# A change to a kernel

A Trainium2 kernel in raw Bass. Each change is traced through the code before it is run; then its result is given, and at the end why.

## The inputs

From the reference program:

~~~python
D_MODEL = 1024
BATCH = 1
SEQ = 1024
DEPTH = 1
DEC_BATCH = 1
DEC_SEQ = 32
PAST_LEN = 1024
CHUNK = 64
EPS = 1e-6
D_CONV = D_MODEL
CONV_W = 3
N_HEADS = 8
HEAD_DIM = 64
V_DIM = 2 * HEAD_DIM
QK_WIDTH = N_HEADS * 2 * HEAD_DIM
ATTN_WIDTH = N_HEADS * V_DIM
ROPE_THETA = 10000.0
Q_BLOCK = 128
IN_SPLITS = [D_CONV, 2 * D_CONV, 3 * D_CONV,
             3 * D_CONV + QK_WIDTH,
             3 * D_CONV + 2 * QK_WIDTH,
             3 * D_CONV + 2 * QK_WIDTH + ATTN_WIDTH]
IN_WIDTH = 3 * D_CONV + 2 * QK_WIDTH + ATTN_WIDTH + 2 * D_MODEL
N_KEYS = 128
N_EXPERTS = N_KEYS * N_KEYS
PEER_HEADS = 8
PEER_TOPK = 16
D_KEY = 256
PEER_BLOCK = 128
kernel_name = 'hybrid_conv_diffattn_peer_stream_step'
_drawn_inputs = setup_inputs
def setup_inputs(seed: int = 0) -> dict:
    key = jax.random.key(seed)
    ks = jax.random.split(key, 24)
    L = DEPTH
    nrm = lambda k, shape, scale: jax.random.normal(k, shape, jnp.float32) * scale
    return {
        'x_prompt': nrm(ks[0], (BATCH, SEQ, D_MODEL), 1.0),
        'x_sample': nrm(ks[1], (DEC_BATCH, DEC_SEQ, D_MODEL), 1.0),
        'cache_k': nrm(ks[2], (L, DEC_BATCH, PAST_LEN, N_HEADS, 2, HEAD_DIM), 1.0),
        'cache_v': nrm(ks[3], (L, DEC_BATCH, PAST_LEN, N_HEADS, V_DIM), 1.0),
        'state_conv': nrm(ks[4], (L, DEC_BATCH, CONV_W - 1, D_CONV), 1.0),
        'norm1_g': 1.0 + nrm(ks[5], (L, D_MODEL), 0.02),
        'w_in': nrm(ks[6], (L, D_MODEL, IN_WIDTH), D_MODEL ** -0.5),
        'b_gate': nrm(ks[7], (L, 2, D_MODEL), 0.02),
        'conv_w': nrm(ks[8], (L, CONV_W, D_CONV), CONV_W ** -0.5),
        'q_norm_g': 1.0 + nrm(ks[9], (L, HEAD_DIM), 0.02),
        'k_norm_g': 1.0 + nrm(ks[10], (L, HEAD_DIM), 0.02),
        'lam_q1': nrm(ks[11], (L, HEAD_DIM), 0.1),
        'lam_k1': nrm(ks[12], (L, HEAD_DIM), 0.1),
        'lam_q2': nrm(ks[13], (L, HEAD_DIM), 0.1),
        'lam_k2': nrm(ks[14], (L, HEAD_DIM), 0.1),
        'subln_g': 1.0 + nrm(ks[15], (L, V_DIM), 0.02),
        'w_conv_out': nrm(ks[16], (L, D_CONV, D_MODEL), D_CONV ** -0.5),
        'w_attn_out': nrm(ks[17], (L, ATTN_WIDTH, D_MODEL), ATTN_WIDTH ** -0.5),
        'w_o': nrm(ks[18], (L, D_MODEL, D_MODEL), D_MODEL ** -0.5),
        'norm2_g': 1.0 + nrm(ks[19], (L, D_MODEL), 0.02),
        'peer_wq': nrm(ks[20], (L, D_MODEL, PEER_HEADS * D_KEY), D_MODEL ** -0.5),
        'peer_q_g': 1.0 + nrm(ks[21], (L, D_KEY), 0.02),
        'peer_subkeys': nrm(ks[22], (L, 2, N_KEYS, D_KEY // 2), (D_KEY // 2) ** -0.5),
        'peer_u': nrm(jax.random.fold_in(ks[23], 0), (L, N_EXPERTS, D_MODEL), D_MODEL ** -0.5),
        'peer_v': nrm(jax.random.fold_in(ks[23], 1), (L, N_EXPERTS, D_MODEL), PEER_HEADS ** -0.5),
    }
def setup_inputs(seed=0):
    import zlib
    import numpy as np
    out = dict(_drawn_inputs(seed))
    spreads = {}
    factors = {'b_gate': 4.938, 'q_norm_g': 3.45, 'subln_g': 9.822, 'norm2_g': 4.022, 'peer_q_g': 11.8}
    for name, (base, spread) in spreads.items():
        noise = np.random.default_rng([zlib.crc32(name.encode()), seed]).standard_normal(out[name].shape)
        drawn = base * np.exp(spread * noise) if base else spread * noise
        out[name] = __import__('jax').numpy.asarray(drawn.astype(out[name].dtype))
    for name, factor in factors.items():
        out[name] = (out[name] * factor).astype(out[name].dtype)
    return out
~~~

## The kernel

This version passes the check below. Parts that the changes do not touch are left out, as marked.

~~~python
from contextlib import ExitStack
import numpy as np
import concourse.bass as bass
from concourse import mybir
F32 = mybir.dt.float32
U32 = mybir.dt.uint32
ALU = mybir.AluOpType
ACT = mybir.ActivationFunctionType
AX = mybir.AxisListType
ds = bass.ds
P = 128
D = 1024
DC = D // P
SEQ, DEC = 1024, 32
ROWS = SEQ + DEC
NT = SEQ // P
PAST = 1024
HEADS = 8
HD = 64
VD = 128
GROUPS = 4
GW = 2 * VD
CHUNK = 64
EPS = 1e-6
# ... lines 25 to 27 left out
PART = ROWS // 3
QCOL, KCOL, VCOL = 3 * D, 4 * D, 5 * D
GACOL, GBCOL = 6 * D, 7 * D
TOPK = 16
NKEYS = 128
PH = 8
PQ = 2048
SLOTS = PH * TOPK
RING = 7
WRING = 5
QUAD = 4
# ... lines 39 to 46 stand in the diff
def hold(eng, sem, value, passed):
    eng.wait_ge(sem, value)
    if not isinstance(value, int):
        eng.sem_inc(passed, 1)
def semaphores(ctx, nc, block, names):
    return {n: ctx.enter_context(nc.semaphore(f"{block}_{n}")) for n in names.split()}
def parts(tensor, first, n, width):
    return tensor[:, first:first + n * width].rearrange("p (n w) -> p n w", n=n)
def group_cols(a, col):
    return a[:, ds(col, GW)].rearrange("(c p) n -> p c n", p=P)
def build_norm1(nc, A, keep):
    with ExitStack() as ctx:
        def sb(name, shape, dt=F32):
            return ctx.enter_context(nc.sbuf_tensor("n1_" + name, shape, dt))
# ... lines 61 to 77 left out
        ps = [ctx.enter_context(nc.psum_tensor(f"n1_ps{b}", [P, 2, 512], F32)) for b in range(2)]
# ... lines 79 to 81 left out
        def _(sp):
# ... lines 83 to 97 left out
            def load(t, b, src):
                hold(sp, s["xn_done"], t + 1, s["passed_sp"])
                sp.dma_start(xt[:rows_of(t), b, :], src).then_inc(x_in[b], 16)
# ... lines 101 to 110 left out
        def _(act):
# ... lines 112 to 116 left out
            def keep_turned(t, b):
                n = rows_of(t)
                hold(act, s["tr_done"], t + 3, s["passed_act"])
                nc.scalar.copy(keep["xnT"][:, 0:4, ds(t * P, n)],
                               ps[b][:, 0, :].rearrange("p (c r) -> p c r", c=4)[:, :, 0:n]).then_inc(s["cpa"], 1)
# ... lines 122 to 131 left out
        def _(pool):
            ident = keep["ident"]
            nc.gpsimd.memset(ident[:], 0.0)
            nc.gpsimd.memset(keep["mhalf"][:], -0.5)
# ... lines 136 to 138 left out
            def rsqrt(t, b):
                hold(pool, s["sq_done"], t + 1, s["passed_pool"])
                nc.gpsimd.tensor_scalar(rr[:, b:b + 1], ss[:, b:b + 1], EPS, None, ALU.add)
                pool.drain()
                nc.gpsimd.tensor_tensor(rr[:, b:b + 1], rr[:, b:b + 1], keep["mhalf"][:, 0:1],
                                        ALU.pow).then_inc(s["r_done"], 1)
# ... lines 145 to 149 left out
        def _(dve):
# ... lines 151 to 158 left out
            def keep_turned(t, b):
                n = rows_of(t)
                hold(dve, s["tr_done"], t + 3, s["passed_dve"])
                nc.vector.tensor_copy(keep["xnT"][:, 4:8, ds(t * P, n)],
                                      ps[b][:, 1, :].rearrange("p (c r) -> p c r", c=4)[:, :, 0:n]).then_inc(s["cpd"], 1)
# ... lines 164 to 171 left out
            for k, (ta, tb) in enumerate(((keep["qa"], keep["qb"]), (keep["ka"], keep["kb"]))):
# ... lines 173 to 180 left out
            nc.vector.tensor_reduce(lamd[:], lamp[:], AX.X, ALU.add).then_inc(s["lam_d"], 1)
# ... lines 182 to 184 left out
            nc.vector.tensor_scalar(keep["neglam"][:], keep["neglam"][:], -LAM0, None, ALU.add)
        @block.tensor
        def _(pe):
            pe.sem_inc(s["tr_done"], 2)
            pe.wait_ge(s["ident_done"], 1)
            def tile(t, b):
# ... lines 191 to 194 left out
                for c in range(DC):
                    o = ps[b][:, c // 4, (c % 4) * P:(c % 4) * P + n]
                    last = nc.tensor.transpose(o, xn[:n, b, c * P:(c + 1) * P], keep["ident"][:n, :n])
                last.then_inc(s["tr_done"], 1)
# ... lines 199 to 202 left out
def build_attention(nc, A, keep):
    NU = 2 * (NT + 1)
    with ExitStack() as ctx:
        def sb(name, shape, dt=F32):
            return ctx.enter_context(nc.sbuf_tensor("at_" + name, shape, dt))
        s = semaphores(ctx, nc, "at", "w_in0 w_in1 w_in2 kc_in vc_in pj_done evq evv sq_done ss_done rr_done "
# ... lines 209 to 250 left out
        S = ctx.enter_context(nc.psum_tensor("at_S", [P, 4, 512], F32))
        B = [ctx.enter_context(nc.psum_tensor(f"at_B{k}", [P, 512], F32)) for k in range(4)]
        T = B[0:2]
        O = [B[2][:, 0:GW], B[2][:, GW:2 * GW]]
        F = B[3]
# ... lines 256 to 271 left out
        def _(sp):
# ... lines 273 to 344 left out
        def _(pe):
            def cached_keys(g):
                pe.wait_ge(s["kc_in"], 16 * (g + 1))
                for m in range(4):
                    pe.wait_ge(s["kct_cp"], 4 * g + m + 1)
                    for k in range(4):
                        last = nc.tensor.transpose(S[:, 2 + m % 2, k * P:(k + 1) * P],
                                                   kc[:, 4 * (m % 2) + k, (m // 2) * P:(m // 2 + 1) * P], ident[:])
                    last.then_inc(s["kct_done"], 1)
            def project(g, u):
# ... lines 355 to 363 left out
                for c in range(DC):
                    last = nc.tensor.matmul(B[u % 4][:n, 0:GW], xnT[:, c, t * P:t * P + n], w[kind][:, c, :],
                                            start=(c == 0), stop=(c == DC - 1))
                last.then_inc(s["pj_done"], 1)
            def turn(g, u):
# ... lines 369 to 372 left out
                for h in range(2):
                    src = qf[:n, u % 4, h * P:(h + 1) * P] if kind == 0 else kf[:n, t, h * P:(h + 1) * P]
                    last = nc.tensor.transpose(S[:, u % 2, h * P:h * P + n], src, ident[:n, :n])
                last.then_inc(s["tr_done"], 1)
            def score(g, i, components=(0, 1)):
                h, t = divmod(i, NT + 1)
                n, nk = rows_of(t), keys(t)
                for c in components:
# ... lines 381 to 391 left out
                    for k, keys_ap in parts:
                        last = nc.tensor.matmul(o[:, k:k + keys_ap.shape[1]], q, keys_ap, start=True, stop=True)
                    last.then_inc(s["sc_done"], 1)
            def turn_weights(g, i):
# ... lines 396 to 402 left out
                for k in range(blocks):
                    m = min(P, nk - k * P)
                    o = T[0][:m, k * DEC:(k + 1) * DEC] if t == NT else T[k // 4][:, (k % 4) * P:(k % 4 + 1) * P]
                    last = nc.tensor.transpose(o, p[:n, i % 2, 0, k * P:k * P + m], ident[:n, :n])
                    if k == min(3, blocks - 1) and t < NT or t == NT and k == blocks - 1:
                        last.then_inc(s["at_a"], 1)
                    elif k == blocks - 1:
                        last.then_inc(s["at_d"], 1)
# ... lines 411 to 414 left out
            def weigh(g, i):
# ... lines 416 to 422 left out
                for k in range(blocks):
# ... lines 424 to 429 left out
                    last = nc.tensor.matmul(O[i % 2][:n, 0:VD], a, v, start=(k == 0), stop=(k == blocks - 1))
                last.then_inc(s["pv_done"], 1)
            def conv_unit(g, i, halfway=None):
# ... lines 433 to 443 left out
                for c in range(DC):
                    if halfway and c == DC // 2:
                        halfway()
                    last = nc.tensor.matmul(F[:, 0:PART], wf[m % 2][:, c, :], xnT[:, c, part * PART:(part + 1) * PART],
                                            start=(c == 0), stop=(c == DC - 1))
                last.then_inc(s["f_done"], 1)
# ... lines 450 to 485 left out
        def _(act):
# ... lines 487 to 507 left out
            def exps(g, i, components=(0, 1)):
                t = i % (NT + 1)
                n, nk = rows_of(t), keys(t)
                for c in components:
                    act.wait_ge(s["mx_done"], 2 * NU * g + 2 * i + c + 1)
                    nc.scalar.activation(p[:n, i % 2, c, 0:nk], scores(c, t, n)[:, 0:nk], ACT.Exp, scale=QKS,
                                         bias=nb[:n, i % 2, c:c + 1],
                                         accum_out=Z[:n, i % 2, c:c + 1]).then_inc(s["ex_done"], 1)
            def keep_weights(g, i):
# ... lines 517 to 519 left out
                if t == NT:
                    last = PAST // P * DEC
                    nc.scalar.copy(aT[:, i % 2, 0:last], T[0][:, 0:last])
                    nc.scalar.copy(aT[:DEC, i % 2, last:cols], T[0][:DEC, last:cols]).then_inc(s["tc_a"], 1)
# ... lines 524 to 544 left out
            with act.Fori(0, GROUPS) as g:
# ... lines 546 to 556 left out
                exps(g, 0)
                for i in range(NU):
                    before_sample = i % (NT + 1) == NT - 1
                    if i + 1 < NU:
                        exps(g, i + 1, (0,) if before_sample else (0, 1))
# ... lines 562 to 565 left out
                    if before_sample:
                        exps(g, i + 1, (1,))
# ... lines 568 to 570 left out
        def _(pool):
            def rsqrt(dst, src, done):
                nc.gpsimd.tensor_scalar(dst, src, EPS, None, ALU.add)
                pool.drain()
                nc.gpsimd.tensor_tensor(dst, dst, keep["mhalf"][:dst.shape[0], 0:dst.shape[1]],
                                        ALU.pow).then_inc(done, 1)
# ... lines 577 to 591 left out
        def _(dve):
            def segs(ap):
                return ap.rearrange("p (a d) -> p a d", d=HD)
            def mean_square(g, u):
                n = rows_of(u % (NT + 1))
                dve.wait_ge(s["sq_done"], NU * g + u + 1)
                nc.vector.tensor_reduce(ss[:n, u % 2, :], segs(sq[:n, u % 2, :]), AX.X, ALU.add).then_inc(s["ss_done"], 1)
            def rotate(g, u):
# ... lines 600 to 602 left out
                ta, tb = ((keep["qa"], keep["qb"]), (keep["ka"], keep["kb"]))[kind]
# ... lines 604 to 622 left out
                nc.vector.tensor_tensor(dst, t1[:n, :], t2[:n, :], ALU.add).then_inc(s["qf_done"], 1)
# ... lines 624 to 636 left out
            def difference(g, i):
# ... lines 638 to 646 left out
                nc.vector.scalar_tensor_tensor(out=p[:n, i % 2, 0, 0:nk], in0=p[:n, i % 2, 0, 0:nk],
                                               scalar=rz[:n, 0:1], in1=p[:n, i % 2, 1, 0:nk],
                                               op0=ALU.mult, op1=ALU.add).then_inc(s["a_done"], 1)
# ... lines 650 to 662 left out
            def conv_step(g, i):
                half, (kind, part) = i // 9, divmod(i % 9, 3)
                cc = g * 2 + half
                if kind == 1:
# ... lines 667 to 670 left out
                    for (zp, up), (_, cp) in zip(part_pieces(F, U[:, 2:], part, 2), part_pieces(F, C, part, 0)):
                        last = nc.vector.tensor_tensor(up, zp, cp, ALU.mult)
                    last.then_inc(s["u_done"], 1)
                elif kind == 2:
                    if part == 0:
# ... lines 676 to 678 left out
                        for j in (1, 2):
                            dve.drain()
                            nc.vector.scalar_tensor_tensor(out=Y[:], in0=U[:, j:j + m], scalar=cw[:, j, ds(cc, 1)],
                                                           in1=Y[:], op0=ALU.mult, op1=ALU.add)
# ... lines 683 to 689 left out
                    for (zp, yp), (_, op) in zip(part_pieces(F, Y, part, 2), part_pieces(F, cvr[:, half, :], part, 0)):
                        last = nc.vector.tensor_tensor(op, zp, yp, ALU.mult)
                    last.then_inc(s["y_done"], 1)
# ... lines 693 to 723 left out
def plan(rb):
    n = BLOCKS[rb][1]
    first, ahead, rate, gap = PLAN[rb]
    at, ends = first * (ahead if first < 0 else rate), []
    def slot_of(at):
        return at / (ahead if at < 0 else rate)
    for j in range(MID):
        if j == 40:
            at += gap * rate
            ends.append(slot_of(at))
            at += gap * rate
        at += 6 * 512 if 32 <= j < 40 else 8 * n + (3 * 256 if j >= 40 else 0)
        ends.append(slot_of(at))
    return ends[:40] + ends[41:], ends[40]
def low_block(keep, slot):
    return keep["low"][:, slot * D:(slot + 1) * D]
def advance(steps, k):
    while steps[0] <= k:
        steps[0] = next(steps[1], SLOTS * (NT + 2))
def started(steps):
    return [next(steps), steps]
def build_tail(nc, A, keep):
    with ExitStack() as ctx:
        def sb(name, shape, dt=F32):
            return ctx.enter_context(nc.sbuf_tensor("tl_" + name, shape, dt))
        s = semaphores(ctx, nc, "tl", "consts gain setup xn_in cv_in o_in x_in x1_out xs_out z_done a_used d_used mix_done "
                       "x_done sq_done se_done r_done xn_done xt_done xtc qt_done sm_done sc_cp sc_out qss_done rq_done "
# ... lines 751 to 753 left out
        landed = [ctx.enter_context(nc.semaphore(f"tl_landed{k}")) for k in range(RING)]
# ... lines 755 to 757 left out
        LAST = NT * SLOTS + DEC
        PASSES = len(BLOCKS)
        ringx = sb("ringx", [P, (RING - 4) * 2 * D])
        ring = [parts(keep["mix"] if k < 4 else ringx, k % 4 * 2 * D, 2, D) for k in range(RING)]
# ... lines 762 to 767 left out
        X = sb("X", [P, 3, D])
# ... lines 769 to 782 left out
        qss = sb("qss", [P, 3 * PH])
        rq = sb("rq", [P, (NT + 1) * PH])
# ... lines 785 to 803 left out
        hg = sb("hg", [P, TOPK])
        hw = sb("hw", [P, TOPK])
        dg = sb("dg", [P, DIAGS, P])
        ps = ctx.enter_context(nc.psum_tensor("tl_ps", [P, 8, 512], F32))
        acc = ps[:, 0:2, :].rearrange("p a b -> p (a b)")
        ident = keep["ident"]
        block = ctx.enter_context(nc.Block())
        def rows_in(ap, t):
            return ap[t * P:t * P + rows_of(t), :]
        def x_rows(t):
# ... lines 814 to 823 stand in the diff
        def _(sp):
            def load_mid(m):
                if m >= WRING:
                    sp.wait_ge(s["z_done"], m - WRING + 1)
                sp.dma_start(low_block(keep, m % WRING), A["wall"][m % MID]).then_inc(l_in[m % WRING], 16)
            def load_merge(rb):
                col, n, _ = BLOCKS[rb]
                if rb:
                    sp.wait_ge(s["z_done"], MID * rb)
                    sp.wait_ge(s["sm_done"], 16 * rb)
                for dst, src, done in ((cvT, "cv_t", "cv_in"), (oT, "o_t", "o_in")):
                    sp.dma_start(dst[:, :, 0:n], A[src].rearrange("(c p) r -> p c r", p=P)[:, :, col:col + n]).then_inc(s[done], 16)
            def load_xn(rb):
                col, n, _ = BLOCKS[rb]
                if rb > 1:
                    sp.wait_ge(s["z_done"], MID * (rb - 1) + 32)
# ... lines 840 to 856 left out
            for rb in range(PASSES):
                tiles = BLOCKS[rb][2]
                for m in range(MID):
                    if m == 45:
                        for i, t in enumerate(tiles):
                            sp.wait_ge(s["x_done"], 3 * rb + i + 1)
                            sp.dma_start(rows_in(A["x1"], t), X[:rows_of(t), i, :]).then_inc(s["x1_out"], 16)
                        for i, t in enumerate(tiles):
                            sp.wait_ge(s["xn_done"], 3 * rb + i + 1)
                            sp.dma_start(rows_in(A["xs"], t), X[:rows_of(t), i, :]).then_inc(s["xs_out"], 16)
                    if rb * MID + m >= WRING:
                        load_mid(rb * MID + m)
                    if rb and m == 2:
                        load_merge(rb)
                    if m == 54 and rb + 1 < PASSES:
# ... lines 872 to 878 left out
        def _(pool):
            nc.gpsimd.memset(ones[:], 1.0)
            nc.gpsimd.memset(ssx[:], 1.0)
            nc.gpsimd.memset(qss[:], 1.0)
# ... lines 883 to 889 left out
                nc.gpsimd.affine_select(out=sel[:], in_=sel[:], compare_op=ALU.not_equal, fill=1.0, base=-DEC * q,
                                        pattern=[[-1, DEC]], channel_multiplier=1)
                pool.drain()
            pool.sem_inc(s["sel_done"], 1)
            def middle(rb):
                ends, turn = plan(rb)
                tiles = BLOCKS[rb][2]
                for i, t in enumerate(tiles):
                    n = rows_of(t)
# ... lines 899 to 916 stand in the diff
                                   A["sc"][t, u % 2 * 2:u % 2 * 2 + 2, :, :].rearrange("q p n -> p q n")).then_inc(sc_in[u % 2], 16)
            def gather(q):
                t, k = divmod(q, SLOTS)
                if k % 64 == 0:
                    pool.wait_ge(s["idx_ready"], 2 * t + k // 64 + 1 if t < NT else NU + 1)
                if q >= RING:
                    if npe(q + 1 - RING) > npe(q - RING):
                        pool.wait_ge(s["used_pe"], npe(q + 1 - RING))
                    else:
                        pool.wait_ge(s["used_dve"], ndve(q + 1 - RING))
# ... lines 927 to 942 stand in the diff
                pe.wait_ge(l_in[b % WRING], 16 * (b // WRING + 1))
            def middle(rb):
                col, n, tiles = BLOCKS[rb]
                base, ab, db = MID * rb, 32 * rb, 16 * rb
                ends, turn = plan(rb)
                src = (xn0 if rb == 0 else xnr, cvT, xn0 if rb == 0 else xnr, oT)
                def small(qb):
# ... lines 950 to 956 stand in the diff
                        at = i * PH + qb // 2
                        nc.tensor.matmul(ps[:, 7, at:at + 1], qsq[:, qb % 3, i * P:(i + 1) * P], ones[:],
                                         start=(qb == 0 and i == 0), stop=(qb % 2 == 1), skip_group_check=True)
                        last = nc.tensor.matmul(ps[:, 4 + i, qb % 4 * P:(qb % 4 + 1) * P], qT[:, qb % 3, i * P:(i + 1) * P],
                                                skT[:, qb % 2, :], start=True, stop=True)
                    last.then_inc(s["sm_done"], 1)
                for j in range(32):
                    cc, k = divmod(j, 4)
                    for c in range(DC):
                        yield ends[j] - (DC - 1 - c) * (ends[1] - ends[0]) / DC
# ... lines 967 to 975 left out
                                pe.wait_ge(s["cv_in" if k == 1 else "o_in"], 16 * (rb + 1))
                            landed_block(base + j)
                        w = low_block(keep, (base + j) % WRING).rearrange("p (c n) -> p c n", c=DC)
                        last = nc.tensor.matmul(ps[:, 2 + k, 0:n], w[:, c, :], src[k][:, c, 0:n], start=(c == 0), stop=(c == DC - 1))
                    last.then_inc(s["z_done"], 1)
                for c in range(DC):
                    for i, t in enumerate(tiles):
                        m = rows_of(t)
                        for h in range(2):
# ... lines 985 to 991 stand in the diff
                                                    low_block(keep, (base + 32 + c) % WRING)[:, h * 512:(h + 1) * 512],
                                                    start=(c == 0), stop=(c == DC - 1))
                    last.then_inc(s["z_done"], 1)
                for i, t in enumerate(tiles):
                    m = rows_of(t)
                    for h in range(2):
                        yield turn + i + h / 2
                        if h == 0:
                            pe.wait_ge(s["xn_done"], 3 * rb + i + 1)
                        for c in range(4 * h, 4 * h + 4):
                            last = nc.tensor.transpose(ps[:, 2 + 2 * i + h, c % 4 * P:c % 4 * P + m], X[:m, i, c * P:(c + 1) * P],
                                                       ident[:m, :m])
                    last.then_inc(s["xt_done"], 1)
                for qb in range(2 * PH):
                    for c in range(DC):
                        yield ends[40 + qb] - (DC - c) * (ends[41] - ends[40]) / (DC + 1)
                        if c == 0:
                            if qb == 0:
                                pe.wait_ge(s["xtc"], 3 * (rb + 1))
                            if qb >= 2:
                                pe.wait_ge(s["a_used"], ab + 16 + qb - 1)
                            landed_block(base + 40 + qb)
                        w = low_block(keep, (base + 40 + qb) % WRING).rearrange("p (c n) -> p c n", c=DC)
                        last = nc.tensor.matmul(ps[:, 2 + qb % 2, 0:n], w[:, c, :], xT[:, c, 0:n], start=(c == 0), stop=(c == DC - 1))
                    last.then_inc(s["z_done"], 1)
                    if qb:
                        yield ends[40 + qb]
                        small(qb - 1)
                yield ends[MID - 1] + 2
                small(2 * PH - 1)
            def weigh(q):
                t, k = divmod(q, SLOTS)
                pe.wait_ge(s["dg_done"], npe(q) + 1)
                if k == 0 and t:
                    pe.wait_ge(s["part_done"], t)
                final = SLOTS - 1 if t < NT else DEC - 1
                for h in range(2):
                    last = nc.tensor.matmul(acc[:, h * 512:(h + 1) * 512], dg[:, npe(q) % DIAGS, :],
# ... lines 1030 to 1038 stand in the diff
                if q >= 0 and not by_dve(q):
                    weigh(q)
            pe.wait_ge(s["sel_done"], 1)
            pe.wait_ge(s["acc_done"], NT + 1)
            for h in range(2):
                last = nc.tensor.matmul(ps[:DEC, 2 + h, :], sel[:], xb[:, 1, h * 512:(h + 1) * 512], start=True, stop=True)
            last.then_inc(s["fin_d"], 1)
        @block.scalar
        def _(act):
            def middle(rb):
                col, n, tiles = BLOCKS[rb]
                base, ab, db = MID * rb, 32 * rb, 16 * rb
                ends, turn = plan(rb)
                def spread(ap):
                    return ap.unsqueeze(1).to_broadcast([P, P // DEC, DEC])
                for cc in range(DC):
                    for k in range(2):
                        yield ends[4 * cc + 2 * k] + 2
# ... lines 1057 to 1061 left out
                        nc.scalar.activation(G[:, k, 0:n], ps[:, 2 + 2 * k, 0:n], ACT.Sigmoid, bias=bg[:, k, cc:cc + 1]).then_inc(s["a_used"], 1)
                for i, t in enumerate(tiles):
                    m = rows_of(t)
                    yield ends[39] + 3 + i
                    if rb and i == 0:
                        act.wait_ge(s["sc_out"], 192 * rb)
# ... lines 1068 to 1071 left out
                for i, t in enumerate(tiles):
                    m = rows_of(t)
                    yield turn + i + 2
                    act.wait_ge(s["xt_done"], 3 * rb + i + 1)
                    for h in range(2):
                        nc.scalar.copy(xT[:, 4 * h:4 * h + 4, i * P:i * P + m],
                                       ps[:, 2 + 2 * i + h, :].rearrange("p (c r) -> p c r", c=4)[:, :, 0:m])
                    act.drain().then_inc(s["xtc"], 1)
                def keep_scores(quad):
                    act.wait_ge(s["sm_done"], 16 * rb + 4 * quad + 4)
                    at = 4 * rb + quad
                    if at:
                        act.wait_ge(s["sc_out"], 48 * at)
                    for i in range(3):
                        nc.scalar.copy(stage[:, i, :], ps[:, 4 + i, :]).then_inc(s["sc_cp"], 1)
                    act.wait_ge(s["sc_cp"], 3 * (at + 1))
                    for i, t in enumerate(tiles):
                        act.dma_start(A["sc"][t, quad], stage[:, i, :]).then_inc(s["sc_out"], 16)
                for qb in range(2 * PH):
                    yield ends[40 + qb] + 2
                    act.wait_ge(s["z_done"], base + 40 + qb + 1)
                    if qb >= 3:
                        act.wait_ge(s["sm_done"], 16 * rb + qb - 2)
                    z = ps[:, 2 + qb % 2, :]
                    full = min(n, 2 * P) if n < 3 * P else n
                    nc.scalar.activation(qsq[:, qb % 3, 0:full], z[:, 0:full], ACT.Square, scale=256 ** -0.5)
                    nc.scalar.copy(qT[:, qb % 3, 0:full], z[:, 0:full])
                    if full < n:
                        nc.scalar.activation(qsq[:, qb % 3, full:].rearrange("p (a b) -> p a b", b=DEC), spread(z[:, full:n]),
                                             ACT.Square, scale=256 ** -0.5)
                        nc.scalar.copy(qT[:, qb % 3, full:].rearrange("p (a b) -> p a b", b=DEC), spread(z[:, full:n]))
                    act.drain().then_inc(s["qt_done"], 1)
                    act.sem_inc(s["a_used"], 1)
                    if qb % 4 == 1 and qb > 4:
                        yield ends[40 + qb] + 3
                        keep_scores(qb // 4 - 1)
                yield ends[MID - 1] + 5
                keep_scores(3)
            def exps():
                for u in range(NU):
                    yield unit_at(u, 12) + 1
                    act.wait_ge(s["gm_done"], u + 1)
                    nc.scalar.activation(best[:], best[:], ACT.Exp).then_inc(s["ge_done"], 1)
# ... lines 1115 to 1129 left out
                    nc.scalar.activation(dg[:, npe(q) % DIAGS, :], ident[:], ACT.Copy, scale=hw[:, j:j + 1]).then_inc(s["dg_done"], 1)
            def load_x1(t):
                act.wait_ge(s["x1_out"], 48 * (t // 3 + 1))
                act.dma_start(xa[:rows_of(t)], rows_in(A["x1"], t)).then_inc(s["xa_in"], 16)
            def load_row(t):
                act.wait_ge(s["xs_out"], 48 * (t // 3 + 1))
                if t < NT:
                    act.dma_start(xb[:, t % 2, :], rows_in(A["xs"], t)).then_inc(s["xb_in"], 16)
                else:
# ... lines 1139 to 1153 stand in the diff
                    load_row(t + 1)
                if k == 8 and t:
                    act.wait_ge(s["acc_done"], t)
                    act.dma_start(A["y_prompt"][0, (t - 1) * P:t * P, :], xa[:]).then_inc(s["y_out"], 16)
                if k == 20 and t:
                    act.wait_ge(s["y_out"], 16 * t)
                    load_x1(t)
                slot(q)
        @block.vector
        def _(dve):
            def head_first(u, h):
                half = u % 2
                if h == 0:
                    dve.wait_ge(sc_in[half], 16 * (u // 2 + 1))
                src = [sch[:, half, 2 * h + c, :] for c in range(2)]
                for c in range(2):
                    nc.vector.max(m16[:, c, 0:8], src[c])
                dve.drain()
                for c in range(2):
                    nc.vector.max_index(itop[:, h, c, 0:8], m16[:, c, 0:8], src[c])
                    nc.vector.match_replace(sw2[:, c, :], m16[:, c, 0:8], src[c], LOW)
                dve.drain()
            def head_second(h):
# ... lines 1177 to 1181 left out
                nc.vector.tensor_tensor(cand[:].rearrange("p (i j) -> p i j", i=TOPK),
                                        m16[:, 0, :].unsqueeze(2).to_broadcast([P, TOPK, TOPK]),
                                        m16[:, 1:2, :].to_broadcast([P, TOPK, TOPK]), ALU.add)
                dve.drain()
            def head_third(h):
                nc.vector.max(best[:, h, 0:8], cand[:])
                dve.drain()
                nc.vector.max_index(pick[:, h, 0:8], best[:, h, 0:8], cand[:])
                nc.vector.match_replace(cand2[:], best[:, h, 0:8], cand[:], LOW)
                dve.drain()
                nc.vector.max(best[:, h, 8:16], cand2[:])
                dve.drain()
                nc.vector.max_index(pick[:, h, 8:16], best[:, h, 8:16], cand2[:])
# ... lines 1195 to 1201 stand in the diff
                nc.vector.tensor_tensor(best[:], best[:], gs[:].unsqueeze(2).to_broadcast([P, 4, TOPK]), ALU.subtract)
                dve.drain()
                nc.vector.tensor_tensor(best[:], best[:], scale.unsqueeze(2).to_broadcast([P, 4, TOPK]),
                                        ALU.mult).then_inc(s["gm_done"], 1)
            def places():
                flat = pick[:].rearrange("p h k -> p (h k)")
                nc.vector.tensor_scalar(pk[:, 0, :], flat, 4, None, ALU.logical_shift_right)
                nc.vector.tensor_scalar(pk[:, 1, :], flat, TOPK - 1, None, ALU.bitwise_and)
                nc.vector.tensor_copy(itf[:], itop[:])
# ... lines 1211 to 1214 left out
            def keys_of(c):
# ... lines 1216 to 1221 left out
                nc.vector.tensor_reduce(e01[:, c], oh[:], AX.X, ALU.add)
                dve.drain()
            def weights_end(u):
                place, slots = u // 2 % 2, slice(u % 2 * 64, u % 2 * 64 + 64)
                nc.vector.scalar_tensor_tensor(out=idx[:, place, slots], in0=e01[:, 0].rearrange("p h k -> p (h k)"),
                                               scalar=float(NKEYS), in1=e01[:, 1].rearrange("p h k -> p (h k)"),
                                               op0=ALU.mult, op1=ALU.add)
                nc.vector.drain().then_inc(s["idx_ready"], 1)
                dve.wait_ge(s["ge_done"], u + 1)
                nc.vector.tensor_reduce(gs[:], best[:], AX.X, ALU.add)
# ... lines 1232 to 1237 left out
            def routing():
                for u in range(NU):
                    for j in range(12):
                        yield unit_at(u, j)
                        if j % 3 == 0:
                            head_first(u, j // 3)
                        elif j % 3 == 1:
                            head_second(j // 3)
                        else:
                            head_third(j // 3)
                    yield unit_at(u, 12)
                    weights_start(u)
                    places()
                    for c in range(2):
                        yield unit_at(u, 13 + c)
                        keys_of(c)
                    yield unit_at(u, 15)
                    weights_end(u)
            def middle(rb):
                col, n, tiles = BLOCKS[rb]
                base, ab, db = MID * rb, 32 * rb, 16 * rb
                ends, turn = plan(rb)
                for cc in range(DC):
                    for k in range(2):
                        yield ends[4 * cc + 2 * k + 1] + 2
                        dve.wait_ge(s["a_used"], ab + 2 * cc + k + 1)
                        dve.wait_ge(s["z_done"], base + 4 * cc + 2 * k + 2)
                        nc.vector.tensor_tensor(M[:, k, 0:n], ps[:, 3 + 2 * k, 0:n], G[:, k, 0:n], ALU.mult).then_inc(s["d_used"], 1)
                    dve.drain()
                    nc.vector.tensor_tensor(mixT[:, cc, 0:n], M[:, 0, 0:n], M[:, 1, 0:n], ALU.add).then_inc(s["mix_done"], 1)
                    dve.drain()
                for i, t in enumerate(tiles):
                    m = rows_of(t)
                    yield ends[39] + 2 + i
                    dve.wait_ge(s["x_in"], 48 * (rb + 1))
                    dve.wait_ge(s["z_done"], base + 40)
                    nc.vector.tensor_tensor(X[:m, i, :], ps[:m, 2 + 2 * i:4 + 2 * i, :].rearrange("p a b -> p (a b)"), X[:m, i, :],
                                            ALU.add).then_inc(s["x_done"], 1)
                for i, t in enumerate(tiles):
                    m = rows_of(t)
                    yield turn - 2 + i / 2
                    dve.wait_ge(s["sq_done"], 3 * rb + i + 1)
                    nc.vector.tensor_scalar(rx[:m, i:i + 1], ssx[:m, i:i + 1], EPS, None, ALU.add).then_inc(s["se_done"], 1)
                for i, t in enumerate(tiles):
                    m = rows_of(t)
                    yield turn - 1 + i
                    if rb == 0 and i == 0:
                        dve.wait_ge(s["gain"], 16)
                    dve.wait_ge(s["r_done"], 3 * rb + i + 1)
# ... lines 1287 to 1295 stand in the diff
                    dve.wait_ge(s["xb_in"], 16 * (t + 1) if t < NT else 16 * (NT + 4))
                dve.wait_ge(landed[q % RING], 16 * (q // RING + 1))
                nc.vector.tensor_tensor_reduce(out=ring[q % RING][:, 0, :], in0=ring[q % RING][:, 0, :], in1=xb[:, t % 2, :],
                                               scale=1.0, scalar=0.0, op0=ALU.mult, op1=ALU.add,
                                               accum_out=hd[:, k % TOPK:k % TOPK + 1]).then_inc(s["dots_done"], 1)
            def add_row(q):
                t, k = divmod(q, SLOTS)
                dve.wait_ge(s["hw_done"], ndve(q) + 1)
                dve.wait_ge(s["xa_in"], 16 * (t + 1))
                if ndve(q):
                    dve.wait_ge(s["used_dve"], ndve(q))
                nc.vector.scalar_tensor_tensor(out=xa[:], in0=ring[q % RING][:, 1, :], scalar=hw[:, k % TOPK:k % TOPK + 1],
                                               in1=xa[:], op0=ALU.mult, op1=ALU.add).then_inc(s["used_dve"], 1)
            def add_part(t):
                dve.wait_ge(s["used_pe"], npe((t + 1) * SLOTS))
                dve.wait_ge(s["xa_in"], 16 * (t + 1))
                if ndve((t + 1) * SLOTS):
                    dve.wait_ge(s["used_dve"], ndve((t + 1) * SLOTS))
                nc.vector.tensor_tensor(xa[:], acc[:, :], xa[:], ALU.add).then_inc(s["part_done"], 1)
                nc.vector.drain().then_inc(s["acc_done"], 1)
            dve.wait_ge(s["consts"], 48)
            for c in range(2):
# ... lines 1318 to 1326 stand in the diff
            for q in range(LAST):
                t, k = divmod(q, SLOTS)
                if q == NT * SLOTS:
                    for p in range(4):
                        quad = slice(p * DEC, (p + 1) * DEC)
                        nc.vector.tensor_copy(idx[quad, 1, 0:DEC], idx[quad, 0, quad])
                        nc.vector.tensor_copy(gw[quad, 1, 0:DEC], gw[quad, 0, quad])
                    nc.vector.drain().then_inc(s["idx_ready"], 1)
                    dve.sem_inc(s["gw_done"], 1)
                dot(q)
                if k == 1 and t:
                    add_part(t - 1)
                for step in steps:
                    advance(step, q)
                if q >= 2 and by_dve(q - 2):
                    add_row(q - 2)
            dve.wait_ge(s["used_pe"], npe(LAST))
# ... lines 1344 to 1347 left out
            nc.vector.tensor_tensor(xb[:DEC, 1, :], ps[:DEC, 2:4, :].rearrange("p a b -> p (a b)"), xa[:DEC, :], ALU.add)
            nc.vector.drain().then_inc(s["acc_done"], 1)
def build(nc, A):
    with ExitStack() as ctx:
        def sb(name, shape, dt=F32):
            return ctx.enter_context(nc.sbuf_tensor(name, shape, dt))
        keep = {"ident": sb("ident", [P, P]), "mhalf": sb("mhalf", [P, 8]), "mix": sb("mix", [P, DC * D]),
                "low": sb("low", [P, DC * D])}
        with ExitStack() as trunk:
            def tsb(name, shape):
                return trunk.enter_context(nc.sbuf_tensor(name, shape, F32))
            keep["xnT"] = tsb("xnT", [P, DC, ROWS])
            for name in ("qa", "qb", "ka", "kb"):
# ... lines 1361 to 1378 left out
def rope_tables():
    half = HD // 2
    inv = np.float32(10000.0) ** (-np.arange(half, dtype=np.float32) / np.float32(half))
# ... lines 1382 to 1389 left out
def laid_out(inputs):
# ... lines 1391 to 1395 left out
    wq = lhs_blocks(np.asarray(inputs["peer_wq"])[0]).reshape(2 * PH, P, D)
# ... lines 1397 to 1401 left out
def program(nc, in_arrays):
# ... lines 1403 to 1405 left out
    for name, (shape, _) in OUTPUTS.items():
# ... lines 1407 to 1414 left out
def kernel(**inputs):
# ... lines 1416 to 1426 left out
    return tuple(np.asarray(got[f"out_{name}"]).reshape(shape) for name, (_, shape) in OUTPUTS.items())
~~~

## The check

Each version is built for the chip and then run in the instruction-level simulator with its race detector on. The run must end, and the outputs must be finite and agree with the reference within bounds. A version can fail by a data race, a semaphore race, a deadlock, NaN or inf, wrong values, a read of memory that it has not written, or a refusal by the build. The simulator fills memory that was never written with NaN and refuses most reads of bytes that still belong to an earlier tile. The race detector takes semaphore waits and drains, with what follows from them, as order. Queue order serves between TensorE's matmuls and transposes, except in the row-tile case below; on another engine it does not order a compute instruction's write after an earlier compute instruction's read, whatever the distance. It also counts as data races, when nothing orders them, two engines on one PSUM bank and 32-partition quadrant, reads included; two matmuls from different row tiles of one tiling mode into one bank and quadrant; and two Pool instructions in which different Q7 cores both read or both write the same 16 partitions, the cores being counted from each operand's start partition. A wait on an engine's compute instruction covers its earlier compute instructions. Most reads of SBUF or PSUM bytes last written under another tensor's name are refused, padding included.

## Change 1, to the kernel above

~~~diff
--- before.py
+++ after.py
@@ -39,8 +39,8 @@
 DIAGS = 4
 BLOCKS = ((0, 3 * P, (0, 1, 2)), (3 * P, 3 * P, (3, 4, 5)), (6 * P, 2 * P + DEC, (6, 7, 8)))
 MID = 56
-START = -20
-PLAN = ((0, 1, 1, 0), (-18, 1600, 700, 7), (262, 1, 420, 7))
+START = -140
+PLAN = ((-133.2, 1600, 1600, 7), (-5, 1600, 700, 7), (262, 1, 420, 7))
 DVE_TO, DVE_EVERY = 256, 4
 def rows_of(t):
     return DEC if isinstance(t, int) and t == NT else P
@@ -814,10 +814,12 @@
             return A["x_sample"][0] if t == NT else A["x_prompt"][0, t * P:(t + 1) * P, :]
         def unit_at(u, j):
             if u == 0:
-                return j - 18
+                return j - 16
             if u < 4:
-                return (1, 42, 84)[u - 1] + 5 * j // 2
+                return (3, 44, 84)[u - 1] + 5 * j // 2
             return (u // 2 - 1) * SLOTS + 3 + u % 2 * 60 + 7 * j // 2
+        def heads(ap, half):
+            return ap.rearrange("p (i h) -> p i h", h=PH)[:, :, 4 * half:4 * half + 4]
         def table(t):
             return t % 2 if t < NT else 1
         @block.sync
@@ -899,18 +901,19 @@
                     yield turn - 1 + i / 2 + RING - 3
                     pool.wait_ge(s["se_done"], 3 * rb + i + 1)
                     nc.gpsimd.tensor_tensor(rx[:n, i:i + 1], rx[:n, i:i + 1], keep["mhalf"][:n, 0:1], ALU.pow).then_inc(s["r_done"], 1)
-                yield ends[MID - 1] + 4 + RING - 3
-                pool.wait_ge(s["qss_done"], rb + 1)
-                for i in range(3):
-                    at = (tiles[0] + i) * PH
-                    last = nc.gpsimd.tensor_tensor(rq[:, at:at + PH], qss[:, i * PH:(i + 1) * PH], keep["mhalf"][:, 0:PH], ALU.pow)
-                last.then_inc(s["rq_done"], 1)
+                for half in range(2):
+                    yield ends[47 + 8 * half] + 4 + RING - 3
+                    pool.wait_ge(s["qss_done"], 2 * rb + half + 1)
+                    for i in range(3):
+                        at, src = (tiles[0] + i) * PH + 4 * half, i * PH + 4 * half
+                        last = nc.gpsimd.tensor_tensor(rq[:, at:at + 4], qss[:, src:src + 4], keep["mhalf"][:, 0:4], ALU.pow)
+                    last.then_inc(s["rq_done"], 1)
             def scores():
                 for u in range(NU):
                     t = u // 2
                     ready = plan(t // 3)[0][MID - 1] + 8 if t >= 3 else -1
-                    yield max(unit_at(u - 2, 16), unit_at(u - 1, 3), ready) + RING if u > 2 else -1
-                    pool.wait_ge(s["sc_out"], 16 * 12 * (t // 3 + 1))
+                    yield max(unit_at(u - 2, 16), unit_at(u - 1, 3), ready) + RING if u > 2 else (-18, -1, -1)[u]
+                    pool.wait_ge(s["sc_out"], 16 * (6 if u == 0 else 12 * (t // 3 + 1)))
                     if u >= 2:
                         pool.wait_ge(s["idx_ready"], u - 1)
                     pool.dma_start(sch[:, u % 2, :, :].rearrange("p (q k) d -> p q (k d)", q=2),
@@ -927,16 +930,14 @@
                 nc.gpsimd.indirect_dma_start(
                     out=ring[q % RING].rearrange("p a d -> p (a d)"), out_offset=None, in_=A["peer_uv"],
                     in_offset=bass.IndirectOffsetOnAxis(ap=idx[:, table(t), k:k + 1], axis=0)).then_inc(landed[q % RING], 16)
-            for _ in middle(0):
-                pass
             loads = started(scores())
-            advance(loads, -1)
-            steps = [started(middle(rb)) for rb in range(1, PASSES)]
-            for q in range(LAST):
+            steps = [started(middle(rb)) for rb in range(PASSES)]
+            for q in range(START, LAST):
                 for step in steps:
                     advance(step, q)
                 advance(loads, q)
-                gather(q)
+                if q >= 0:
+                    gather(q)
         @block.tensor
         def _(pe):
             def landed_block(b):
@@ -950,7 +951,7 @@
                     pe.wait_ge(s["qt_done"], 16 * rb + qb + 1)
                     if qb == 0:
                         pe.wait_ge(s["setup"], 2)
-                        pe.wait_ge(s["rq_done"], rb)
+                        pe.wait_ge(s["rq_done"], 2 * rb)
                     if qb % 4 == 0:
                         pe.wait_ge(s["sc_cp"], 12 * rb + 3 * (qb // 4))
                     for i in range(3):
@@ -985,7 +986,7 @@
                             yield ends[32 + c] - (5 - 2 * i - h) * (ends[33] - ends[32]) / 6
                             if c == 0 and i == 0 and h == 0:
                                 pe.wait_ge(s["mix_done"], DC * (rb + 1))
-                                pe.wait_ge(s["rq_done"], rb)
+                                pe.wait_ge(s["rq_done"], 2 * rb)
                             if i == 0 and h == 0:
                                 landed_block(base + 32 + c)
                             last = nc.tensor.matmul(ps[:m, 2 + 2 * i + h, :], mixT[:, c, i * P:i * P + m],
@@ -1030,9 +1031,7 @@
                                             ring[q % RING][:, 1, h * 512:(h + 1) * 512], start=k == 0,
                                             stop=k == final, skip_group_check=True)
                 last.then_inc(s["used_pe"], 1)
-            for _ in middle(0):
-                pass
-            steps = [started(middle(rb)) for rb in range(1, PASSES)]
+            steps = [started(middle(rb)) for rb in range(PASSES)]
             for q in range(START, LAST):
                 for step in steps:
                     advance(step, q)
@@ -1139,15 +1138,14 @@
                     for q in range(4):
                         act.dma_start(xb[q * DEC:(q + 1) * DEC, t % 2, :], rows_in(A["xs"], t)).then_inc(s["xb_in"], 16)
             act.wait_ge(s["consts"], 48)
-            for _ in middle(0):
-                pass
-            load_row(0)
-            load_x1(0)
-            steps = [started(exps())] + [started(middle(rb)) for rb in range(1, PASSES)]
+            steps = [started(exps())] + [started(middle(rb)) for rb in range(PASSES)]
             for q in range(START, LAST):
                 t, k = divmod(q, SLOTS)
                 for step in steps:
                     advance(step, q)
+                if q == -6:
+                    load_row(0)
+                    load_x1(0)
                 if q < 0:
                     continue
                 if k == 4 and t < NT:
@@ -1195,7 +1193,7 @@
                 dve.drain()
             def weights_start(u):
                 t = u // 2
-                dve.wait_ge(s["rq_done"], t // 3 + 1)
+                dve.wait_ge(s["rq_done"], 2 * (t // 3) + u % 2 + 1)
                 scale = rq[:, t * PH + u % 2 * 4:t * PH + u % 2 * 4 + 4]
                 nc.vector.tensor_copy(gs[:], best[:, :, 0])
                 dve.drain()
@@ -1287,9 +1285,11 @@
                     dve.wait_ge(s["x1_out"], 48 * rb + 48)
                     nc.vector.scalar_tensor_tensor(out=X[:m, i, :], in0=X[:m, i, :], scalar=rx[:m, i:i + 1], in1=g2b[:m],
                                                    op0=ALU.mult, op1=ALU.mult).then_inc(s["xn_done"], 1)
-                yield ends[MID - 1] + 4
-                dve.wait_ge(s["sm_done"], 16 * (rb + 1))
-                nc.vector.tensor_scalar(qss[:], ps[:, 7, 0:3 * PH], EPS, None, ALU.add).then_inc(s["qss_done"], 1)
+                for half in range(2):
+                    yield ends[47 + 8 * half] + 4
+                    dve.wait_ge(s["sm_done"], 16 * rb + 8 * (half + 1))
+                    nc.vector.tensor_scalar(heads(qss[:], half), heads(ps[:, 7, 0:3 * PH], half), EPS, None,
+                                            ALU.add).then_inc(s["qss_done"], 1)
             def dot(q):
                 t, k = divmod(q, SLOTS)
                 if k == 0:
@@ -1318,9 +1318,7 @@
                 nc.vector.tensor_scalar(skT[:, c, :], skT[:, c, :], gq[:, c:c + 1], None, ALU.mult)
             dve.wait_ge(s["setup"], 1)
             nc.vector.drain().then_inc(s["setup"], 1)
-            for _ in middle(0):
-                pass
-            steps = [started(middle(rb)) for rb in range(1, PASSES)] + [started(routing())]
+            steps = [started(middle(rb)) for rb in range(PASSES)] + [started(routing())]
             for q in range(START, 0):
                 for step in steps:
                     advance(step, q)
~~~

### Trace

1. The diff, hunk by hunk.
- `START` becomes -140; `PLAN[0]` becomes (-133.2, 1600, 1600, 7) and `PLAN[1]` starts at -5.
- `unit_at` moves units 0, 1 and 2; `heads` views a `[P, 24]` range as 3 tiles by 8 heads and takes 4 heads.
- Pool: `rq` is made in two halves per pass, so `rq_done` rises by two a pass. Waits on `qss_done` become 2*rb+half+1. The load of unit 0 waits for `sc_out` 96 instead of 192.
- Pool, PE, ACT and DVE: `middle(0)` is stepped by slots instead of being drained first. `load_row(0)` and `load_x1(0)` move to slot -6.
- PE: two waits on `rq_done` go from `rb` to `2 * rb`.
- DVE: `weights_start` waits for `rq_done` 2*(t//3)+u%2+1. The read of `ps[:, 7, 0:24]` into `qss` is split in two, at `sm_done` 16*rb+8 and 16*rb+16.

2. Slots of pass 0. n is 384, so each of the first 40 blocks takes 3072/1600 = 1.92 slots. `ends[0]` = -131.28 and `ends[39]` = -56.4. `turn` = -49.4, and a second gap gives -42.4. The last 16 blocks cost 3840/1600 = 2.4 each, so `ends[40]` = -40, `ends[47]` = -23.2, `ends[49]` = -18.4 and `ends[55]` = -4. All of it begins after `START`.

3. Semaphore totals for `rq_done` and `qss_done`. DVE gives two `qss_done` a pass, and Pool waits for 1, 2, 3, 4, 5, 6. Pool gives two `rq_done` a pass. For u=0, `weights_start` waits for 1; u=1 for 2; u=6 (t=3) for 3; u=17 (t=8) for 6. At `qb == 0` of pass 1 PE waits for 2, which are both halves of pass 0. The counts match.

4. Operands of the halves. `heads(qss[:], half)` is `[P, 3, 4]` with steps 8 and 1; the source in PSUM has the same shape and stays within bank 7. VectorE may read PSUM, and the output is fp32 in SBUF. `rq[:, at:at + 4]` with `at` = (tiles[0]+i)*8+4*half covers heads 0-3, then 4-7. Pool's operands are in SBUF. These are legal, and `qss` was set to 1.0 before.

5. Unit 0's scores. It reads quads 0 and 1. ACT issues three DMAs per quad, 48 each, so 96 follows both quads provided that quad 2 cannot fill the count. `keep_scores(2)` has `act.wait_ge(s["sc_out"], 48 * at)` at `at` = 2 before its copies, so its DMAs are issued only after 96. The early read is covered.

6. PSUM bank 7 under the split: who orders the first half's read against PE? In `small(qb)` PE writes `ps[:, 7, at:at + 1]` with `at = i * PH + qb // 2`, for all 16 values of qb and all 128 partitions. qb 0..7 fill heads 0-3, so the columns read by half 0 are complete at `sm_done` 16*rb+8. Yet qb = 8 goes on to write columns 4, 12 and 20 of the same bank and the same four quadrants.

7. PE's waits before `small(8)` in pass 0: `qt_done` 9; `sc_cp` 12*0+3*2 = 6, because 8 % 4 == 0; the waits on `setup` and `rq_done` belong to `qb == 0` alone. Between `small(7)` and `small(8)` the projection of qb=9 waits on `a_used` and its landed block. `a_used` at that point is incremented by ACT.

8. Does any of those carry DVE's read? `sc_cp` 6 comes from ACT's `keep_scores(1)`, which waits for `sm_done` 8 and `sc_out` 48. `qt_done` comes from ACT's squares, which wait on `z_done` and `sm_done`. None waits on `qss_done` or `rq_done`. ACT's first printed wait on a later DVE result is `gm_done` in `exps` at `unit_at(0, 12) + 1` = -3, well after ACT's work for qb 8 and 9, at -18.8 and `ends[49] + 2` = -16.4, and `keep_scores(1)` at -15.4. DVE's read sits at -19.2; slots are only program positions on each engine and order nothing across them.

9. So after `sm_done` 8, DVE's `tensor_scalar` from bank 7 and PE's matmuls of `small(8)` into bank 7 are concurrent by the semaphores. The columns differ, but the Trainium skill's PSUM page says that a TensorE write and a VectorE read of one bank and quadrant collide, disjoint columns included. The check counts this as a data race. Previously the only read into `qss` waited for 16*(rb+1), after every write of the pass, and the next pass's first write waited for `rq_done`. Pass 1 has the same gap at `small(8)`, and pass 2 too.

10. Second half: read at `sm_done` 16*rb+16; the next write to bank 7 is by the following pass's matmuls from `mixT`, behind `rq_done` 2*(rb+1), and Pool gave that after `qss_done` 2*(rb+1). This one is closed.

11. Liveness near slot 0. Pool's loads of units 1 and 2 run at -1, before `gather(0)`, and wait for `sc_out` 192. The last 48 come from ACT's `keep_scores(3)` at `ends[55] + 5` = 1, after ACT's `slot(0)`. If `slot(0)` waits on `dots_done` of q=0, then dot(0) needs `gather(0)`, and a cycle closes: Pool, ACT, DVE, Pool. The opening lines of `slot` are left out, so this stays a possible hang and not a proven one. DVE's half 1 at slot 0 comes after `dot(0)`; the first to need it are Pool's `rq` at 4 and unit 1 at 33.

12. The moved ACT loads. `load_row(0)` waits for `xs_out` 48, which SP raises without needing anything ACT does after slot -6, since `xn_done` of pass 0 is near slot -48. DVE's `xb_in` wait still guards dot(0).

13. Weighing. The unordered pair on bank 7 is certain from printed lines on every schedule and occurs first near slot -19, ahead of the possible hang at slot 0. The forecast is a data race reported between DVE's first-half read and PE's `small(8)`, with a deadlock as the runner-up.

Verdict before the run: it fails with a data race (chance of passing: 4 in 100).

### Result

The version failed with a data race.

~~~text
PsumBankConflict: PSUM bank conflict (core 0): PE WRITE(tl_ps) and the earlier DVE READ(tl_ps) both use PSUM bank 7, partitions 0-31, and nothing orders them: the earlier instruction is DVE instruction #1416 and engine PE is only synchronized with DVE instructions through #1415.
Prior Instruction I-21554 : DVE TensorScalarPtr wait:S[tl_sm_done]>=8 out=[dt.float32@tl_qss_set:[[24, 128], [8, 3], [1, 4]]] in=[dt.float32@tl_ps_set+3584:[[4096, 128], [8, 3], [1, 4]], 0.000001] op0=AluOpType.add reverse0=False op1=AluOpType.bypass reverse1=False apply_transpose=False is_tensor_scalar_addr=False is_scalar_tensor_tensor=False is_tensor_tensor_scan=False negate_second_output=False  update:S[tl_qss_done]++1
Current Instruction I-8965 :  PE Matmult wait:S[tl_sc_cp]>=6 out=[dt.float32@tl_ps_set+3588:[[4096, 128], [1, 1]]] in=[dt.float32@tl_ones_set:[[1, 128], [1, 1]], dt.float32@tl_xr_set+6912:[[9216, 128], [1, 128]]] start_tensor_calc=False stop_tensor_calc=False tile_size=(128, 128) tile_position=(0, 0) 
~~~

## Trying a fix

Steps 6 to 9 found it: PE I-8965, small(8) in column 4 of bank 7 (byte 3588), waits for sc_cp 6, while DVE I-21554, instruction #1416, reads that bank after sm_done 8. PE must wait for qss_done 2*rb+1 at qb 8 in every pass.

~~~diff
--- before.py
+++ after.py
@@ -41,5 +41,5 @@
 MID = 56
 START = -140
-PLAN = ((-133.2, 1600, 1600, 7), (-5, 1600, 700, 7), (262, 1, 420, 7))
+PLAN = ((-135.2, 1600, 1600, 7), (-5, 1600, 700, 7), (262, 1, 420, 7))
 DVE_TO, DVE_EVERY = 256, 4
 def rows_of(t):
@@ -903,5 +903,5 @@
                     nc.gpsimd.tensor_tensor(rx[:n, i:i + 1], rx[:n, i:i + 1], keep["mhalf"][:n, 0:1], ALU.pow).then_inc(s["r_done"], 1)
                 for half in range(2):
-                    yield ends[47 + 8 * half] + 4 + RING - 3
+                    yield ends[48 + 7 * half] + 2 + 2 * half + RING - 3
                     pool.wait_ge(s["qss_done"], 2 * rb + half + 1)
                     for i in range(3):
@@ -955,4 +955,6 @@
                     if qb % 4 == 0:
                         pe.wait_ge(s["sc_cp"], 12 * rb + 3 * (qb // 4))
+                    if qb == PH:
+                        pe.wait_ge(s["qss_done"], 2 * rb + 1)
                     for i in range(3):
                         at = i * PH + qb // 2
@@ -1287,5 +1289,5 @@
                                                    op0=ALU.mult, op1=ALU.mult).then_inc(s["xn_done"], 1)
                 for half in range(2):
-                    yield ends[47 + 8 * half] + 4
+                    yield ends[48 + 7 * half] + 2 + 2 * half
                     dve.wait_ge(s["sm_done"], 16 * rb + 8 * (half + 1))
                     nc.vector.tensor_scalar(heads(qss[:], half), heads(ps[:, 7, 0:3 * PH], half), EPS, None,
~~~

The wait orders the read before small(8). Two hidden hangs are also removed. In pass 2 DVE waited at slot 573 for small(7) at 576, behind weigh(574), which needs dot(574); the read moves to 578, Pool's half to 582, and small(8) is at 584. Pass 0 shifts by two slots, so keep_scores(3) precedes slot(0), which likely waits for dot(0). Left-out waits and hazards of the interleaved pass 0 remain the main risk. Chance of passing: 74 in 100.

The patched version deadlocked.

~~~text
DeadlockException: Deadlock detected!
simulate(): machine quiescent with 8 timeline(s) still parked — deadlock:
  Core 0: ACT waits for PE, PE waits for ACT.
  The program has branches, so an instruction said to be still to come may never run.
  Core 0: ACT is stuck at I-13677 (Activation, kernel.py:1063): tl_z_done (Sem181) is 56 and must be >= 57. PE I-9093 (Matmult, kernel.py:982) would add 1, but comes 14 instructions after I-9078, where PE is stuck; 111 more instructions would add to it.
  Core 0: PE is stuck at I-9078 (EventSemaphore, just before kernel.py:982): tl_sc_cp (Sem194) is 9 and must be >= 12. ACT I-13680 (TensorCopy, kernel.py:1087) would add 1, but comes 2 instructions after I-13677, where ACT is stuck; 26 more instructions would add to it.
[cut]
~~~

### A second try, on top of the first

The bank race is gone, but moving PLAN[0] by two slots fell short. PE I-9078 waits for sc_cp 12 ahead of pass 1's first block. ACT is stuck in that block's sigmoid, I-13677, slot -1 (ends[0] + 2 = -1.08), ahead of the copy I-13680. keep_scores(3), nominally -1, evidently rounded later. It must come clearly earlier. PLAN[1]'s new -5 hides two more. Pass 1 ends at 186120/700 = 265.9, so small(15) at 267.9 follows pass 2's first matmul at 262.7, where PE likely waits for sc_cp 24. Pool loads unit 6 at 280.9, but DVE waits for it at 259, and gather(280) needs row 273 used. PLAN[1] at -13 ends at 247.6, loading at 263. PLAN[0] at -145.2 puts keep_scores(3) at -11, before the sigmoid at -9.

~~~diff
--- before.py
+++ after.py
@@ -40,6 +40,6 @@
 BLOCKS = ((0, 3 * P, (0, 1, 2)), (3 * P, 3 * P, (3, 4, 5)), (6 * P, 2 * P + DEC, (6, 7, 8)))
 MID = 56
-START = -140
-PLAN = ((-135.2, 1600, 1600, 7), (-5, 1600, 700, 7), (262, 1, 420, 7))
+START = -150
+PLAN = ((-145.2, 1600, 1600, 7), (-13, 1600, 700, 7), (262, 1, 420, 7))
 DVE_TO, DVE_EVERY = 256, 4
 def rows_of(t):
~~~

Pass 0 now leaves small(15) at -14 and keep_scores(3) at -11, ahead of pass 1's first matmul at -12.76 and sigmoid at -9.08 on their engines. Pass 1 keeps its last scores at 252.6, before pass 2 at 262.7. Unit 6's load at 263 needs only rows up to 255 used. Bank 7 keeps its wait, with read 212 before small(8) at 215. Left-out waits that assume other distances, and a race first visible now, remain the risk. Chance of passing: 75 in 100.

The patched version passed the check.

The pass confirms the `qss_done` wait with both schedule moves; it does not prove each of those, and was not on a chip. The patch cures the race and hang but gives up eight slots of `PLAN[1]`'s delay. "byte 3588" is an element offset; "in every pass": `weigh` likely orders passes 1 and 2. "Two hidden hangs are also removed" was premature; `slot(0)`, `sc_cp` 24 and rounding were inferred.

## Why change 1 failed

The deciding rule is in the Trainium skill's PSUM page: a TensorE write and a VectorE read overlapping in one bank and quadrant raise `PSUM_COLLISION`, disjoint columns included, and the colliding read mostly returns wrong data. Before the change the only read into `qss` followed every write of its pass, and the next pass's first write waited for `rq_done`.

The second fault follows from in-order queues: an engine must not meet a wait whose increment depends on work placed later in its own queue. PE's first block of pass 1 needs ACT's last score copies of pass 0, so those copies must precede ACT's first sigmoid of pass 1, which needs that block. Draining `middle(0)` first had guaranteed this. Stepping it by slots leaves it to `PLAN`, and the change's own slots, 1 for the copies and -1 for the sigmoid, had them reversed. PE's queue had the same inversion. `keep_scores(3)` waits for `small(15)`, which the change put at slot -2, behind the first block of pass 1 at slot -4.

The trace in hindsight. The forecast was right. Steps 6 to 9 decided it, up to the last sentence of step 9, which does not hold for passes 1 and 2. There DVE's read sits at slots 226 and 573 and PE's `small(8)` at 233 and 584. In between PE runs `weigh`, whose `dg_done` wait likely follows dots that DVE takes after its read; the lines between dot and diagonal are partly left out. Pass 0 has no `weigh` before slot 0, so its pair is unordered. The same `weigh` makes slot 573 too early: `small(7)` comes at 576, behind weights that need later dots, a likely hang that the patched version avoids by reading at 578.

Step 11's possible hang rested on the left-out `slot`, and no run settles it. The trace missed a nearer hang, between `keep_scores(3)` and the first sigmoid of pass 1, which the second run showed. It also missed unit 6: Pool would load its scores at slot 281, while DVE waits for them at 259 and Pool's gathers need later rows used. In the patched version `ends[55]` of pass 0 is -145.2 + 76.8 + 14 + 38.4 = -16, so `keep_scores(3)` runs near slot -11, and unit 6 is loaded at 263.

To carry over. When one PSUM read after a whole group of matmuls is split into earlier partial reads, check that TensorE's next write to that bank and quadrant is ordered after each partial read, by a wait of its own or through other waits, even where the columns are disjoint. When a drained phase becomes stepped work, also check on each engine that what the next phase waits for is queued before that phase's own waits.
